# A change to a kernel

A Trainium2 kernel in Tile. Each change is traced through the code before it is run; then its result is given, and at the end why.

## The inputs

From the reference program:

~~~python
D_MODEL = 1024
BATCH = 1
SEQ = 1024
DEPTH = 1
DEC_BATCH = 8
DEC_SEQ = 4
PAST_LEN = 8192
PAGE_SIZE = 128
A_WIDTH = D_MODEL // 2
A_GROUPS = 4
A_GROUP_DIM = A_WIDTH // A_GROUPS
CHUNK = 128
B_HEADS = 8
HEAD_DIM = 64
B_WIDTH = B_HEADS * HEAD_DIM
KV_HEADS = 2
GQA = B_HEADS // KV_HEADS
BLOCK = 64
N_SELECT = 16
WINDOW = 512
CMP_HIDDEN = HEAD_DIM
N_KV_SLOTS = 6
N_PAGED_SLOTS = 4
QBLOCK = 128
D_FF = ((8 * D_MODEL // 3) + 127) // 128 * 128
CONV_W = 3
EPS = 1e-6
NEG = -1e30
FORCE_SCORE = 1e4
PAD_POS = -(2 ** 30)
KV_COLS = N_KV_SLOTS * KV_HEADS * HEAD_DIM
IN_COLS = 2 * A_WIDTH + B_WIDTH + KV_COLS + 3 * B_HEADS + 2 * D_MODEL
SPLIT_IDX = (2 * A_WIDTH, 2 * A_WIDTH + B_WIDTH, 2 * A_WIDTH + B_WIDTH + KV_COLS,
             2 * A_WIDTH + B_WIDTH + KV_COLS + 3 * B_HEADS)
kernel_name = "hybrid_gmlp_nsa_convffn_adaln_step"
~~~

The reference program's inputs, by name, type and shape:

~~~text
x_prompt: float32 [1, 1024, 1024]
x_sample: float32 [8, 4, 1024]
cache_kv: float32 [1, 640, 128, 4, 2, 64]
state_kv_win: float32 [1, 8, 512, 2, 2, 64]
state_ffn_conv: float32 [1, 8, 2, 5632]
page_table: int32 [8, 64]
c_prompt: float32 [1, 1024]
c_sample: float32 [8, 1024]
w_ada: float32 [1, 1024, 6144]
b_ada: float32 [1, 6144]
g_norm1: float32 [1, 1024]
w_in: float32 [1, 1024, 4376]
ln_v_g: float32 [1, 512]
ln_v_b: float32 [1, 512]
w_spatial: float32 [1, 4, 128, 128]
b_spatial: float32 [1, 4, 128]
cmp_pe: float32 [1, 2, 64, 64]
cmp_w1: float32 [1, 2, 64, 64, 64]
cmp_b1: float32 [1, 2, 64]
cmp_w2: float32 [1, 2, 64, 64]
cmp_b2: float32 [1, 2, 64]
w_branch_a: float32 [1, 512, 1024]
w_branch_b: float32 [1, 512, 1024]
w_out: float32 [1, 1024, 1024]
g_norm2: float32 [1, 1024]
w_up: float32 [1, 1024, 5632]
w_conv: float32 [1, 3, 5632]
b_conv: float32 [1, 5632]
w_down: float32 [1, 2816, 1024]
g_final: float32 [1024]
~~~

## The kernel

This version passes the check below. Parts that the changes do not touch are left out, as marked.

~~~python
from contextlib import ExitStack
import concourse.bass as bass
import concourse.tile as tile
from concourse import mybir
F32 = mybir.dt.float32
F32R = mybir.dt.float32r
BF = mybir.dt.bfloat16
I32 = mybir.dt.int32
AF = mybir.ActivationFunctionType
OP = mybir.AluOpType
AX = mybir.AxisListType
PSUM = bass.MemoryType.PSUM
R = 1056
NP = 1024
CH = ((0, 384), (384, 768), (768, 1056))
HR, HB = 528, 264
# ... lines 17 to 19 left out
US = 2265
# ... lines 21 to 28 left out
class TP:
# ... lines 30 to 39 left out
    def release(self):
        self.pool.release()
def step_kernel(tc, A):
# ... lines 43 to 45 left out
    def mm(out, lhsT, rhs, start, stop, skip=False):
        m, n = lhsT.shape[-1], rhs.shape[-1] if len(rhs.shape) == 2 else rhs.shape[-1] * rhs.shape[-2]
        spent[0] += n * m * 4 / 128 if lhsT.dtype == F32 else n
        return pe.matmul(out, lhsT, rhs, start=start, stop=stop, skip_group_check=skip)
# ... lines 50 to 57 left out
    def new_pool(name, side=None):
        kw = {} if side is None else {"side": side}
        return TP(tc.alloc_tile_pool(name=name, bufs=1, reuse_waits="tile", **kw))
    dram = TP(tc.alloc_tile_pool(name="dram", bufs=1, space=bass.MemoryType.DRAM))
    def psum_pool(n):
        return TP(tc.alloc_tile_pool(name=f"psum{n}", bufs=1, reuse_waits="tile", space=PSUM))
    psum = psum_pool(0)
    def pA():
        return psum([128, 512], F32, "A", 4)
    def pT():
        return psum([128, 512], F32, "T", 2)
    def pU():
        return psum([128, 512], F32, "U", 2)
    def pD():
        return psum([128, 2, 512], F32, "D", 2)
    def pM():
# ... lines 74 to 76 left out
    S = new_pool("slots")
    NS = 24
    def slot(dt=F32):
        return S([128, R], dt, "S", NS)
    ident = C([128, 128])
    pool.memset(ident, 1.0)
    pool.affine_select(out=ident, in_=ident, pattern=[[-1, 128]], compare_op=OP.is_equal,
                       fill=0.0, base=0, channel_multiplier=1)
# ... lines 85 to 96 left out
    for kk in range(-3, 4):
        pool.affine_select(out=rep, in_=rep, pattern=[[-1, 128]], compare_op=OP.not_equal,
                           fill=1.0, base=32 * kk, channel_multiplier=1)
# ... lines 100 to 105 left out
    pool.affine_select(out=cmp01, in_=cmp01, pattern=[[128, 8], [-64, 16]], compare_op=OP.is_ge,
                       fill=0.0, base=1 - 64, channel_multiplier=1)
# ... lines 108 to 166 left out
    W = new_pool("weights", "right")
    wq, RAWS = sync, 4
    R1 = new_pool("r1", "right")
# ... lines 170 to 172 left out
    pool.affine_select(out=hblk, in_=hblk, pattern=[[-16, 2], [0, 64]], compare_op=OP.is_ge,
                       fill=0.0, base=0, channel_multiplier=1)
    pool.affine_select(out=hblk, in_=hblk, pattern=[[16, 2], [0, 64]], compare_op=OP.is_ge,
                       fill=0.0, base=15, channel_multiplier=-1)
    cT = R0([128, 8, 9])
    sync.dma_start(cT, A["cT"])
    X = R0([128, 8, R])
# ... lines 180 to 193 left out
    act.activation(th, cT, AF.Tanh, scale=0.5)
# ... lines 195 to 197 left out
    WP = 524
# ... lines 199 to 206 left out
        ps = bank()
# ... lines 208 to 214 left out
        pt = bank2()
# ... lines 216 to 260 left out
        roots.append(dve.scalar_tensor_tensor(y, t, 1.5, y, op0=OP.add, op1=OP.mult))
        return y
    def modulate(t, f, scale, shift, a, b, eng=dve):
        e = min(b, NP) - a
        act.activation(t[:, 0:e], t[:, 0:e], AF.Identity, scale=scale[:, f, 0:1], bias=shift[:, f, 0:1])
        if b > NP:
            ts = t[:, e:b - a].rearrange("p (b t) -> p b t", t=4)
            eng.tensor_tensor(ts, ts, scale[:, f, 1:9, None].to_broadcast([128, 8, 4]), op=OP.mult)
            eng.tensor_tensor(ts, ts, shift[:, f, 1:9, None].to_broadcast([128, 8, 4]), op=OP.add)
    def split(t, hi, lo):
        act.copy(hi, t)
        dve.tensor_tensor(lo, t, hi.bitcast(F32), op=OP.subtract)
# ... lines 273 to 287 left out
    def wload(src, n):
        raw = W([128, WP], F32, "raw", RAWS)[:, 0:n]
        wq.dma_start(raw, src)
        hi = W([128, WP], F32R, "hi", 4)[:, 0:n]
        lo = W([128, WP], F32R, "lo", 4)[:, 0:n]
        split(raw, hi, lo)
        return hi, lo
    def rows_weights(ch):
        return [wload(A["w_rows"][ch][:, p0 * 262:(p0 + 2) * 262], 524) for p0 in range(0, 8, 2)]
    half = lambda: slot()[:, 0:1024]
    early = {ch: ada_load(ch, half, 2, sync) for ch in (0, 2, 1, 3)}
    wr = rows_weights(2)
    x_stats(0)
    for n, ch in enumerate((0, 2, 1, 3)):
        if n < 2:
            x_stats(n + 1)
        for _ in ada_chunk(ch, early[ch], 2, lambda: slot()[:, 0:512], pU, pT):
            pass
# ... lines 306 to 312 left out
    w1s = [slot() for _ in range(4)]
    for i in range(4):
        sync.dma_start(w1s[i][:, 0:1024], A["w1"][:, i * 8:(i + 1) * 8].rearrange("p d c -> p (d c)"))
    pec = R1([128, 32, 2])
# ... lines 317 to 323 left out
    b2k = C2([128, 1])
    for h in range(2):
        act.dma_start(b2k[64 * h:64 * h + 64], A["b2"][0:64])
    b2v = C2([128, 2, 64])
    act.dma_start(b2v, bass.AP(tensor=A["b2"].tensor, offset=A["b2"].offset + 64, ap=[[0, 128], [0, 2], [1, 64]]))
    wq = act
    A1 = [mod_scale(1, 0, f, 4) for f in (0, 4)]
    B1 = mod[:, 0:8]
    hh = [slot(F32R) for _ in range(8)]
    hl = [slot(F32R) for _ in range(8)]
    def h_tile(k, a, b):
        t = xs[k][:, a:b]
        e = min(b, NP) - a
        if k % 3 == 1:
            act.activation(t[:, 0:e], t[:, 0:e], AF.Identity, scale=A1[k // 4][:, k % 4, 0:1], bias=B1[:, k, 0:1])
        else:
            dve.tensor_scalar(t[:, 0:e], t[:, 0:e], A1[k // 4][:, k % 4, 0:1], B1[:, k, 0:1], op0=OP.mult, op1=OP.add)
        if b > NP:
            ts = t[:, e:b - a].rearrange("p (b t) -> p b t", t=4)
            dve.tensor_tensor(ts, ts, A1[k // 4][:, k % 4, 1:9, None].to_broadcast([128, 8, 4]), op=OP.mult)
            dve.tensor_tensor(ts, ts, B1[:, k, 1:9, None].to_broadcast([128, 8, 4]), op=OP.add)
        hi = act.copy(hh[k][:, a:b], t)
        return hi, (pool if k % 3 == 2 else dve).tensor_tensor(hl[k][:, a:b], t, hh[k][:, a:b].bitcast(F32),
                                                                 op=OP.subtract)
    def weights_t(src, K):
        hi, lo = [], []
        for p0 in range(0, K, 4):
            n = min(4, K - p0)
            a, b = wload(src[:, p0 * 128:(p0 + n) * 128], n * 128)
            for i in range(n):
                hi.append(a[:, i * 128:(i + 1) * 128])
                lo.append(b[:, i * 128:(i + 1) * 128])
        return hi, lo
    def products(w, xh, xl, a, b, evac, behind=(), bank=pA):
        ps = bank()[:, 0:b - a]
        K = len(xh)
        for k in reversed(range(K)):
            with ExitStack() as queue:
                for step, ins in behind:
                    if K - 1 - k >= step:
# ... lines 364 to 368 left out
    def dense(src, K, xh, xl, evac, load_weights=weights_t):
        w = load_weights(src, K)
        for a, b in CH:
            products(w, xh, xl, a, b, evac)
    def after(t):
        dve.tensor_copy(t[0:1, 0:1], G[0:1, 6, 12:13])
        return t
# ... lines 376 to 382 stand in the diff
                hi.append(a[:, i * 262:(i + 1) * 262])
                lo.append(b[:, i * 262:(i + 1) * 262])
        banks = {}
        for tt, k in steps:
            n = 128 if tt < 8 else 32
            c0 = tt * 128
            x0 = min(c0, R - 128)
            if k == 0:
                banks[tt] = pA()[:, 0:262]
            ps = banks[tt]
            mm(ps, hh[k][:, x0:x0 + 128], hi[k], k == 0, False)
            mm(ps, hh[k][:, x0:x0 + 128], lo[k], False, False)
            mm(ps, hl[k][:, x0:x0 + 128], hi[k], False, k == 7)
            if k < 7:
                continue
            ps = ps[c0 - x0:128]
            dve.tensor_copy(G[0:n, tt, 6 * ch:6 * ch + 6], ps[:, 256:262])
            if ch < 2:
                if ch == 0 and tt in VD:
                    dve.tensor_copy(vn[tt][:, ch * 256:(ch + 1) * 256], ps[:, 0:256])
                else:
                    act.copy(vn[tt][:, ch * 256:(ch + 1) * 256], ps[:, 0:256])
# ... lines 405 to 411 stand in the diff
                if tt == 8:
                    dve.tensor_copy(vs_new[0:32], rk)
                continue
            if tt < 8:
                v = rk.rearrange("p (s h e d) -> p s h e d", s=2, h=2, e=2)
                for be in range(2):
                    for dh in range(2):
# ... lines 419 to 425 stand in the diff
    def w1(d, s):
        return w1s[d // 8][:, (d % 8) * 128 + 64 * s:(d % 8) * 128 + 64 * s + 64]
    b1t = C2([128, 1])
    pages, starts, freed = ([], [], []), [], {}
    def load_pages(items, after=None, share=(1, 4, 6), depth=2):
        for n in range(0, len(items), 4):
            i = items[n][2]
            own = 2 if share == "pool" and n == 12 else int(len(starts) % 8 in share) if share != "pool" else 0
            queue, kind = ((sync, mybir.EngineType.SP), (act, mybir.EngineType.Activation),
                           (pool, mybir.EngineType.Pool))[own]
            before = pages[own]
            def load():
                return nc.values_load_multi_w_load_instructions(
                    ptab[i // 64:i // 64 + 1, i % 64:i % 64 + 4], engines=[kind],
                    min_val=0, max_val=639, skip_runtime_bounds_check_because="the table was clamped on chip")[1]
            with ExitStack() as order:
                if len(before) >= depth:
                    order.enter_context(tc.issue_after(before[-depth].ins))
                if own and after is not None:
                    order.enter_context(tc.issue_after(after.ins))
                rs = load()
            for (dst, src, _), r in zip(items[n:n + 4], rs):
                d = queue.dma_start(dst, src[bass.ds(r, 1)].rearrange("g p c -> p (g c)"))
            before.append(d)
            starts.append(d)
    hidden = []
    paged = {}
    def compress_load(n):
# ... lines 454 to 461 stand in the diff
            compress_load(n)
        st, home = paged.pop(n)
        ps = pU()
        for d in range(32):
            for s in range(2):
                m = mm(ps[64 * s:64 * s + 64, 0:128], w1(d, s),
                       st[:, :, s * 128 + 4 * d:s * 128 + 4 * d + 4], d == 0, d == 31)
            if d == 0 and hidden:
# ... lines 470 to 476 stand in the diff
    def compress_end(m=None, bank=None):
# ... lines 478 to 493 stand in the diff
    pool.tensor_copy(xc[:, :, :, 32], pec)
    for c in range(3):
        with behind(last):
            for k in range(8):
                last = h_tile(k, *CH[c])
        rows(2, [(tt, k) for h in (range(4), range(4, 8)) for tt in range(3 * c, 3 * c + 3) for k in h])
    R0.release()
# ... lines 501 to 507 stand in the diff
    dve.memset(kcb, 0.0)
    vcb = C2([128, 4, 128])
    dve.memset(vcb, 0.0)
    ps = pU()
    for d in range(32):
        for s in range(2):
            mm(ps[64 * s:64 * s + 64, 0:33], w1(d, s), xc[:, d, s], d == 0, d == 31)
    dve.tensor_tensor(b1t, ps[:, 32:33], b1, op=OP.add)
    gp = R1([128, 32])
    act.activation(gp.rearrange("p (h n) -> p n h", h=2), ps[:, 0:32].rearrange("p (n h) -> p n h", h=2),
                   AF.Gelu_apprx_tanh, bias=b1t)
    pt = pT()
    for h in range(2):
        mm(pt[64 * h:64 * h + 64, 0:16], w2[0:64, 0], gp[0:64, 16 * h:16 * h + 16], True, True)
    for h in range(2):
        dve.tensor_scalar(kcb[64 * h:64 * h + 64, h], pt[64 * h:64 * h + 64, 0:16],
                          b2k[64 * h:64 * h + 64], None, op0=OP.add)
    pt = pT()
    mm(pt[0:32, 0:64], gp[64:128], w2[64:128, 1], True, True)
    vt = R1([32, 64])
    dve.tensor_tensor(vt, pt[0:32, 0:64], b2v[0:32, 0], op=OP.add)
    for j in range(4):
# ... lines 530 to 535 stand in the diff
    vn = [RV([128, 512]) for _ in range(8)] + [RV([32, 512])]
    lng = after(RV2([128, 512], F32, "sg", 2))
    lnb = after(RV2([128, 512], F32, "sg", 2))
    sync.dma_start(lng, bass.AP(tensor=A["ln"].tensor, offset=A["ln"].offset, ap=[[0, 128], [1, 512]]))
    sync.dma_start(lnb, bass.AP(tensor=A["ln"].tensor, offset=A["ln"].offset + 512, ap=[[0, 128], [1, 512]]))
    wspf = after(RV2([128, 512]))
    wsp = wspf.rearrange("p (g t) -> p g t", g=4)
    sync.dma_start(wsp, A["wspT"])
    pool.affine_select(out=wsp, in_=wsp, pattern=[[0, 4], [1, 128]], compare_op=OP.is_ge,
                       fill=0.0, base=0, channel_multiplier=-1)
    bspf = after(RV2([128, 512]))
    bsp = bspf.rearrange("p (g t) -> p g t", g=4)
    sync.dma_start(bsp, bass.AP(tensor=A["b_sp"].tensor, offset=A["b_sp"].offset,
                                ap=[[0, 128], [128, 4], [1, 128]]))
    wsp4 = RV2([32, 4, 4])
    for b in range(8):
        sync.dma_start(wsp4[4 * b:4 * b + 4], A["wspT"][0:4, :, 0:4])
    wsps = RV2([32, 4, 8, 4])
# ... lines 554 to 564 stand in the diff
        n = 128 if tt < 8 else 32
        st = RV2([128, 6], F32, "bn", 2)[0:n]
        dve.bn_stats(st, vn[tt])
        dve.bn_aggr(mv[0:n, tt], st)
    vv = C2([128, 9])
    dve.tensor_scalar(vv, mv[:, :, 1], EPS, None, op0=OP.add)
    y = newton_rsqrt(vv, 9)
    for tt in range(9):
        n = 128 if tt < 8 else 32
        dve.tensor_scalar(vn[tt], vn[tt], mv[0:n, tt, 0:1], y[0:n, tt:tt + 1],
                          op0=OP.subtract, op1=OP.mult)
        dve.tensor_tensor(vn[tt], vn[tt], lng[0:n], op=OP.mult)
        dve.tensor_tensor(vn[tt], vn[tt], lnb[0:n], op=OP.add)
    sync.dma_start(A["o_vch"], vn[8])
    act.activation(G[:, 0:8], G[:, 0:8], AF.Tanh, scale=0.5)
    act.activation(G[0:32, 8], G[0:32, 8], AF.Tanh, scale=0.5)
    dve.tensor_scalar(G[:, 0:8], G[:, 0:8], 0.5, 0.5, op0=OP.mult, op1=OP.add)
# ... lines 582 to 593 stand in the diff
        dense(A["w_t"][j], 8, hh, hl,
              lambda a, b, ps, u=u: act.activation(u[:, a:b], ps, AF.Gelu_apprx_tanh))
        for s in range(3):
            w = 512 if s < 2 else 32
            ps = pT()
            tmp = RV2([128, 512], F32, "sg", 2)
# ... lines 600 to 603 left out
                                  ps.rearrange("p (i t) -> p i t", t=128),
                                  bsp[:, j, None, :].to_broadcast([128, 4, 128]), op=OP.add)
            else:
                mm(ps[:, 0:32], vn[8][:, 128 * j:128 * j + 128], wsps[:, j].rearrange("p b t -> p (b t)"), True, True)
                dve.tensor_tensor(tmp[:, 0:32].rearrange("p (b t) -> p b t", t=4),
                                  ps[:, 0:32].rearrange("p (b t) -> p b t", t=4),
# ... lines 610 to 618 stand in the diff
    QB = C2([128, 8, 2, 4, 4])
    dve.memset(QB, 0.0)
    k_new = C2([128, 2, 32])
    def query(j):
        q = slot()
        dense(A["w_t"][4 + j], 8, hh, hl,
              lambda a, b, ps, t=q: act.mul(t[:, a:b], ps, 0.125))
        for h in range(2):
            dve.tensor_copy(QB[64 * h:64 * h + 64, :, h, :, j],
# ... lines 628 to 642 stand in the diff
    YCW = C2([128, 2, 128])
    def small(w, tag, bufs):
        return C2([128, w], F32, tag, bufs)
    def blocks(gr, bank):
        pt = bank()
        mm(pt[:, 0:24], bt_sel[0:32, gr], G[0:32, 8], True, True)
        gt = small(24, "sm24", 1).rearrange("p (a h) -> p a h", h=8)
        dve.tensor_tensor(gt, pt[:, 0:24].rearrange("p (b h) -> p b h", h=8),
                          head01[:, None, :].to_broadcast([128, 3, 8]), op=OP.mult)
        dve.tensor_reduce(GR[:, gr], gt, axis=AX.X, op=OP.add)
        g4 = small(4, "pg", 1)
        dve.tensor_scalar(g4, cg4, GR[:, gr, 1:2], None, op0=OP.mult)
        ps = bank()
        for i in range(4):
            b = 4 * gr + i
            mm(ps[32 * i:32 * i + 32, 0:128], QB[:, b].rearrange("p h t g -> p (h t g)"), kc_of(b), True, True)
        nm = small(1, "ps", 3)
        dve.tensor_reduce(nm, ps[:, 0:128], axis=AX.X, op=OP.max, negate=True)
        p = small(128, "pa", 3)
        su = small(1, "ps", 3)
        act.activation(p, ps[:, 0:128], AF.Exp, bias=nm, accum_out=su)
        r = small(1, "ps", 3)
# ... lines 665 to 667 left out
        yield US * 6
        pt = bank()
        mm(pt[:, 0:4], rep, g4, True, True)
        dve.tensor_copy(GS[:, 4 * gr:4 * gr + 4], pt[:, 0:4])
        pt = bank()
        mm(pt[:, 0:128], grp, p, True, True)
        MA = small(128, "pa", 3)
# ... lines 675 to 677 left out
        m8 = small(8, "m8", 2)
        dve.max(m8, wk)
        dve.match_replace(wk, m8, wk, -1.0)
        m8 = small(8, "m8", 2)
# ... lines 682 to 685 left out
        pt = bank()
        pe.transpose(pt[:, 0:128], p, ident)
        pct = small(128, "pa", 3)
        act.copy(pct, pt[:, 0:128])
        yield US * 8
        pt = bank()
# ... lines 692 to 696 left out
        po = bank()
        for i in range(4):
            mm(po[32 * i:32 * i + 32, 0:128], pct[:, 32 * i:32 * i + 32], vc_of(4 * gr + i), True, True)
        oc = small(128, "pa", 3)
        dve.tensor_scalar(oc, po[:, 0:128], GR[:, gr, 0:1], None, op0=OP.mult)
        yield US * 2.5
# ... lines 703 to 727 stand in the diff
    KH, KL = [], []
    def key_tiles(j):
        k0, k1 = slot(F32R), slot(F32R)
        l0, l1 = slot(F32R), KX([128, NP], F32R) if j else slot(F32R)
        f = kr_of[j][:, 0:NP]
        for h, k, l in ((0, k0, l0), (1, k1, l1)):
            own, other = slice(64 * h, 64 * h + 64), slice(64 - 64 * h, 128 - 64 * h)
            act.copy(k[own, 0:NP], f[own])
            act.copy(k[other, 0:NP], f[own])
            dve.tensor_tensor(l[own, 0:NP], f[own], k[own, 0:NP].bitcast(F32), op=OP.subtract)
            dve.tensor_copy(l[other, 0:NP], l[own, 0:NP].bitcast(F32))
        KH.append((k0, k1))
        KL.append((l0, l1))
    def queries(i, l):
        c0 = 128 * i
        qs = slot(F32R)
        dve.tensor_copy(qs[0:1, 0:1], l[0:1, 0:1].bitcast(F32))
        for j in range(4):
            q = qt[j][:, c0:c0 + 128]
            for h in range(2):
                own, other = slice(64 * h, 64 * h + 64), slice(64 - 64 * h, 128 - 64 * h)
                c = (4 * h + j) * 128
                act.copy(qs[own, c:c + 128], q[own])
                dve.tensor_tensor(qs[other, c:c + 128], q[own], qs[own, c:c + 128].bitcast(F32), op=OP.subtract)
        return qs
    key_tiles(0)
    key_tiles(1)
    qt = [slot() for _ in range(4)]
    for j in range(4):
        sync.dma_start(qt[j], q_d[j])
    VV = [slot(), slot()]
# ... lines 759 to 769 stand in the diff
    uses = []
    def page_buffer():
        n = len(uses)
        uses.append(None)
        assert n < 4 or uses[n - 4] is not None
        return n, R3S([128, 4, 4, 256], F32, f"st{n % 4}", 1), uses[n - 4] if n >= 4 else None
    YS = R3([128, 8, 32])
    near = {}
    def near_scores(gr):
        use, st, _ = page_buffer()
        st = st.rearrange("p a b c -> p (a b c)")
        wk = st[:, 0:2048].rearrange("p (b n) -> p b n", b=4)
        wv = st[:, 2048:4096].rearrange("p (b k c) -> p b k c", b=4, c=128)
# ... lines 783 to 785 left out
        ps = pM()
# ... lines 787 to 789 left out
        pt = pM()
        for i in range(4):
            mm(pt[32 * i:32 * i + 32, 0:32], QB[:, 4 * gr + i].rearrange("p h t g -> p (h t g)"), k_new[:, 1], True, True)
# ... lines 793 to 797 left out
        dve.tensor_reduce(nm, s, axis=AX.X, op=OP.max, negate=True)
# ... lines 799 to 803 left out
    def near_turn(gr):
        use, wv, s = near[gr]
        pst = R3([128, 640], F32, "pst", 2)
        pt = pM()
        for k in range(4):
            turned_by(pt[:, 128 * k:128 * k + 128], s[:, 128 * k:128 * k + 128])
        act.copy(pst[:, 0:512], pt)
        pt = pM()
# ... lines 812 to 815 left out
    def near_values(gr):
        use, wv, pst = near.pop(gr)
        po = pM()
# ... lines 819 to 824 left out
        uses[use] = act.copy(ow, po[:, 0:128])
        yield US * 2.5
        pt = pM()
# ... lines 828 to 830 left out
    def sel_scores(n):
        b, u = n // 4, n % 4
        if u == 0:
            sel_state[b] = (R3([128, 4], F32, "nm4", 2), R3([128, 4], F32, "s4", 2), [])
        nm4, s4, outs = sel_state[b]
        qb = QB[:, b].rearrange("p h t g -> p (h t g)")
        use, st, after = page_buffer()
        load_pages([(st[:, c, k], A["psel"], b * 64 + 16 * c + 4 * u + k) for c in range(4) for k in range(4)],
# ... lines 839 to 841 left out
        if u == 0:
            w = 544
            pt = pM()
            for c in range(4):
                mm(pt[32 * c:32 * c + 32, 0:32], qb, k_new[:, 0], True, True)
            dve.tensor_tensor(s[:, 512:544], pt[:, 0:32], new_sel[:, b], op=OP.add)
        ps = pM()
# ... lines 849 to 857 left out
        pt = pM()
# ... lines 859 to 879 left out
    def sel_merge(b):
        nm4, s4, outs = sel_state[b]
# ... lines 882 to 886 left out
        pt = pM()
# ... lines 888 to 891 left out
        act.activation(f, nm4, AF.Exp, scale=-1.0, bias=nM)
        sf = R3([128, 4], F32, "sm4", 4)
        dve.tensor_tensor(sf, s4, f, op=OP.mult)
# ... lines 895 to 897 left out
        pt = pM()
# ... lines 899 to 907 left out
        pt = pM()
# ... lines 909 to 911 left out
    def ada_late():
        ch = next(ada_next)
        use, st, _ = page_buffer()
        st = st.rearrange("p a b c -> p (a b c)")
# ... lines 916 to 928 left out
        ps = pM()
# ... lines 930 to 947 left out
        pt = pM()
# ... lines 949 to 957 left out
    def scores(n, branch, heads):
        i, j = units[n]
        qs = tile_of[i][0]
        m4, s4, probs = state[n]
        first, nk = span_of(i, branch)
        ps = pD()
# ... lines 964 to 991 left out
    def attend(n):
        if n >= len(units):
            return []
        i, _ = units[n]
        state[n] = R3([128, 2, 2], F32, "m4", 4), R3([128, 2, 2], F32, "s4a", 4), {}
        return [lambda b=b, hs=hs: scores(n, b, hs) for b in range(2) for hs in (((0,), (1,)) if i >= 4 else ((0, 1),))]
    def turn(n):
        if not 0 <= n < len(units):
            return []
        i, _ = units[n]
# ... lines 1002 to 1029 left out
    def norm(n):
        i, j = units[n]
        s4 = state[n][1]
# ... lines 1033 to 1037 left out
    def values(n):
        i, j = units[n]
        _, _, probs, f = state.pop(n)
# ... lines 1041 to 1057 left out
    def later(steps, wait):
        pending.append([spent[0] + wait, steps])
    def advance(p):
        wait = next(p[1], None)
        if wait is None:
# ... lines 1063 to 1069 left out
    def deal():
        nonlocal m
        one_more()
        if begin is not None and m < 33 and spent[0] >= max(begin + m * every, turned_at[0] + US * 1.2 if m else 0):
            m += 1
            sel_step(m - 1)
    def hurry():
        advance(min(pending, key=lambda p: p[0]))
    held, turned, turned_at = {}, {}, [0]
    def sel_step(m):
        if m:
            while m - 1 not in turned:
                hurry()
            use, st, _ = held.pop(m - 1)
            sel_values(m - 1, use, st, turned.pop(m - 1))
            if m % 4 == 0:
                later(sel_merge(m // 4 - 1), US * 2.5)
        if m < 32:
            held[m] = sel_scores(m)
            turned_at[0] = float("inf")
            def turning():
                turned[m] = sel_turn(m, held[m][2])
                turned_at[0] = spent[0]
                yield from ()
            later(turning(), US * 3)
    UNIT, SEL = 1504, 6400
    every = UNIT * sum(i + 2 + min(i + 1, 5) for i, _ in units[2:]) // 32 + SEL
    begin, m = None, 0
    ya, ah, al = [], [], []
    def ya_load():
        for i in (0, 2):
            use, st, _ = page_buffer()
            st = st.rearrange("p a b c -> p (a b c)")[:, 0:2 * R].rearrange("p (j r) -> p j r", r=R)
            sync.dma_start(st, ya_d[i:i + 2].rearrange("j p r -> p j r"))
            ya.extend([st[:, 0], st[:, 1]])
            uses[use] = ()
        use, st, _ = page_buffer()
        st = st.rearrange("p a b c -> p (a b c)").rearrange("p (m c) -> p m c", c=512)
        sync.dma_start(st, A["w_ba"].rearrange("m p c -> p m c"))
        return st
    def ya_split(j):
        a, l = slot(F32R), slot(F32R)
        split(ya[j], a, l)
        ah.append(a)
        al.append(l)
    def near_turning(gr):
        near_turn(gr)
        yield from ()
    def step(n):
        nonlocal begin, wba
        ds, gs = attend(n), turn(n - 1)
        if n % 4 == 2 and n + 2 < len(units):
            later(qtile(units[n + 2][0]), 0)
        if ds:
            deal()
            ds.pop(0)()
        deal()
        if n >= 2:
            while tile_of[units[n - 2][0]][1] is None:
                hurry()
            values(n - 2)
        if gs:
            norm(n - 1)
        if n == 2:
            begin = spent[0]
        if n in (2, 6):
            near_scores(n // 4)
            later(near_turning(n // 4), US * 4.5)
        if n in (3, 7):
            later(near_values(n // 4), 0)
            one_more()
        rounds = max((len(gs) + 1) // 2, len(ds), 1)
        if n % 4 == 1 and n < 32:
            later(ada_late(), US * 2.5)
        if n >= len(units):
            for j in range(4)[2 * (n - len(units)):2 * (n - len(units)) + 2]:
                ya_split(j)
        for r in range(rounds):
            for _ in range(2):
                deal()
                if gs:
                    gs.pop(0)()
# ... lines 1152 to 1171 stand in the diff
            m += 1
            sel_step(m - 1)
        ma = []
        def branch_a(m, bank):
            w = slot(F32R)
            split(wba[:, m], w[:, 0:512], w[:, 512:1024])
            w = [[w[:, c + 128 * k:c + 128 * k + 128] for k in range(4)] for c in (0, 512)]
            t = slot()
            dve.tensor_copy(t[0:1, 0:1], al[3].bitcast(F32)[0:1, R - 1:R])
            sync.dma_start(t, sig_d[m])
            for a, b in CH:
                products(w, ah, al, a, b,
                         lambda a, b, ps, t=t: dve.tensor_tensor(t[:, a:b], t[:, a:b], ps, op=OP.mult), bank=bank)
                for _ in range(3):
                    one_more()
            ma.append(t)
        for m in range(3):
            branch_a(m, pM)
        while pending:
            hurry()
    psum.release()
    psum = psum_pool(2)
    for gr in range(2):
        for j in range(4):
            for h in range(2):
                own = slice(64 * h, 64 * h + 64)
                dve.tensor_tensor(
                    qt[j][own, NP + 16 * gr:NP + 16 * gr + 16].rearrange("p (b t) -> p b t", t=4),
                    YS[own, 4 * gr:4 * gr + 4].rearrange("p b (h t g) -> p b h t g", h=2, t=4)[:, :, h, :, j],
                    YCW[own, gr].rearrange("p (b h t g) -> p b h t g", b=4, h=2, t=4)[:, :, h, :, j], op=OP.add)
    yh, yl = [], []
    for m in range(3, 8):
        branch_a(m, pA)
    R3S.release()
    R3.release()
    KX.release()
    C2.release()
    W = new_pool("weights3", "right")
    def raw_load(src, late=lambda t: t):
        t = late(W([128, 512], F32, "raw", 6))[:, 0:src.shape[1]]
        sync.dma_start(t, src)
        return t
    def weights(src, K, late=lambda t: t):
        w = [], []
        for k in range(0, K, 4):
            hi, lo = parts(raw_load(src[:, 128 * k:128 * min(k + 4, K)], late))
            w[0].extend(hi)
            w[1].extend(lo)
        return w
    def parts(x):
        n = x.shape[1]
        hi, lo = (W([128, 512], F32R, tag, 4)[:, 0:n] for tag in ("hi", "lo"))
        split(x, hi, lo)
        return [[t[:, c:c + 128] for c in range(0, n, 128)] for t in (hi, lo)]
    N2 = new_pool("n2")
    R4 = new_pool("r4")
    for j in range(4):
        a, l = slot(F32R), slot(F32R)
        split(qt[j], a, l)
        yh.append(a)
        yl.append(l)
    mh = [R4([128, R], F32R) for _ in range(8)]
    ml = [R4([128, R], F32R) for _ in range(8)]
    late = []
    for m in range(8):
        t = slot()
        dve.tensor_copy(t[0:1, 0:1], yl[3].bitcast(F32)[0:1, R - 1:R])
        sync.dma_start(t, sig_d[8 + m])
        def evac(a, b, ps, t=t, m=m):
            ins = dve.tensor_tensor(t[:, a:b], t[:, a:b], ps, op=OP.mult)
            pool.tensor_tensor(t[:, a:b], ma[m][:, a:b], t[:, a:b], op=OP.add)
            late.append(lambda: split(t[:, a:b], mh[m][:, a:b], ml[m][:, a:b]))
            if len(late) > 1:
                with tc.issue_after(ins.ins):
                    late.pop(0)()
        dense(A["w_bb"][m], 4, yh, yl, evac, weights)
    late.pop()()
# ... lines 1249 to 1301 left out
    T2, T3, T1 = ([R5([128, R], F32R) for _ in range(4)] for _ in range(3))
# ... lines 1303 to 1309 left out
    def half_products(w, x, banks, behind=(), start=True):
        steps = list(behind)
        for c in range(2):
            with ExitStack() as queue:
                for step, ins in behind:
                    if c >= step:
                        queue.enter_context(tc.issue_after(ins.ins))
                for k in range(4):
                    hi, lo = (x[k][:, HR * i + HB * c:HR * i + HB * c + HB] for i in range(2))
                    ps = banks[c][:, 0:HB]
                    mm(ps, w[0][k], hi, start and k == 0, False, not start)
                    mm(ps, w[0][k], lo, False, False, not start)
                    mm(ps, w[1][k], hi, False, k == 3, not start)
# ... lines 1323 to 1345 left out
    def first_products(j, behind=()):
        t = slot()
        X = [pA(), pA()]
# ... lines 1349 to 1354 left out
    def pair_weights(j):
        a11, a12, a21, a22 = (raw_load(A["w_up"][n][:, c:c + 512]) for n in (j, 22 + j) for c in (0, 512))
# ... lines 1357 to 1360 left out
        s1, s2, s3, s4 = t0[:, 0:512], t0[:, 512:1024], t1[:, 0:512], t1[:, 512:1024]
# ... lines 1362 to 1370 left out
    def pair(j, cst, raws, sums, add_up, begun=None):
        (a11, a12, a22), (s1, s2, s3, s4) = raws, sums
# ... lines 1373 to 1376 left out
        def product(w, x, X, start=True):
# ... lines 1378 to 1385 left out
        S, Z = [pT(), pT()], [pU(), pU()]
        if begun is None:
            X = [pA(), pA()]
            product(a11, BS[0:4], X)
            p1 = part_of(ug, 2)
# ... lines 1391 to 1403 left out
            end = parts(s4)
            half_products(end, B22, Z, (), False)
            add(ua, 1, Z, half_of(ua))
        else:
            p1, u3 = part_of(begun, 0), part_of(begun, HR)
# ... lines 1409 to 1411 left out
            if j:
                product(s1, T1, Z)
                product(s3, T3, S, False)
                other = p1
            else:
                S, Z = Z, S
                product(s3, T3, S)
                other = half_of(ua)
            for c, c0, n in [(c, c0, n) for _, c, c0, n in pieces(ua, 1)]:
                dve.tensor_tensor(u3(c, c0, n), by4(S[c][:, c0:c0 + n], n), other(c, c0, n), op=OP.add)
            if j == 0:
                Z = [pT(), pT()]
                product(s1, T1, Z)
            add(ug, 1, Z, u3)
            X = [pA(), pA()]
            product(a22, T4, X)
            add(ug, 0, X, u3)
            end = parts(s4)
# ... lines 1430 to 1435 left out
        sa, sg = (t[:, 1026:1026 + 48].rearrange("p (b t) -> p b t", t=6)[:, :, 0:4] for t in (a, g))
# ... lines 1437 to 1445 left out
    T4, B22, F = [], [], []
# ... lines 1447 to 1450 left out
    def sums_of(k):
        h2_tile(k, *done)
        h2_tile(4 + k, *done)
        f = slot()
        F.append((f[:, 0:HR], f[:, HR:R]))
        dve.tensor_tensor(F[k][0], b2(4 + k), b2(k), op=OP.subtract)
        dve.tensor_tensor(F[k][1], F[k][0], b1(k), op=OP.add)
        turned(F[k][1], T2[k])
    loaded = [pair_weights(0)]
    begun = [first_products(0, [(1, m1), (0, m1), (1, m2)])]
# ... lines 1461 to 1481 left out
    for n, j in enumerate(PAIRS):
        end = pair(j, *(pair_weights(j) if j else loaded[0]), begun[j] if j < len(begun) else None)
# ... lines 1484 to 1492 left out
    def ff_pair(c):
        (a, b), k0 = CH[c], len(ff[c])
        w = b - a
        for k in (k0, k0 + 1):
            home = (0 if k < 6 else 1, 2 if k < 6 else 0 if k < 16 else 1, 0 if k < 6 else 1 if k < 16 else 2)[c]
            t = R6([128, 768], F32R, "ff", 16) if home == 1 else R6B([128, 768], F32R, "ff", 6) if home else slot(F32R)
            hi, lo = t[:, 0:w], t[:, 384:384 + w]
# ... lines 1500 to 1504 left out
    def down(m, f, ps, k0, k1, behind=()):
# ... lines 1506 to 1531 left out
    for n, (a, b) in enumerate(CH):
# ... lines 1533 to 1537 left out
        banks = {}
# ... lines 1539 to 1593 left out
def layouts(np, i):
# ... lines 1595 to 1605 left out
    def stat(a):
        K, M = a.shape
        return a.reshape(K // 128, 128, M // 128, 128).transpose(2, 1, 0, 3).reshape(M // 128, 128, K)
    f["w_t"] = stat(wt)
    rows = []
    data = [v[:, 0:256], v[:, 256:512], kv[:, 0:256], np.concatenate([kv[:, 384:512], kv[:, 640:768]], 1)]
# ... lines 1612 to 1643 left out
def kernel(**inputs):
# ... lines 1645 to 1658 left out
    rows, kt = r["o_rows"], r["o_k"]
# ... lines 1660 to 1669 left out
~~~

## The check

Each version is built for the chip and then run in the instruction-level simulator with its race detector on. The run must end, and the outputs must be finite and agree with the reference within bounds. A version can fail by a data race, a semaphore race, a deadlock, NaN or inf, wrong values, a read of memory that it has not written, or a refusal by the build. The simulator fills memory that was never written with NaN and refuses most reads of bytes that still belong to an earlier tile. Tile gives a tile its slot at its first write; tiles of one tag take their slots in the order in which the code first writes them, while other ready work may be reordered; a deadlock over slots is found when the kernel is built. The race detector takes semaphore waits and drains, with what follows from them, as order. Queue order serves between TensorE's matmuls and transposes, except in the row-tile case below; on another engine it does not order a compute instruction's write after an earlier compute instruction's read, whatever the distance. It also counts as data races, when nothing orders them, two engines on one PSUM bank and 32-partition quadrant, reads included; two matmuls from different row tiles of one tiling mode into one bank and quadrant; and two Pool instructions in which different Q7 cores both read or both write the same 16 partitions, the cores being counted from each operand's start partition. A wait on an engine's compute instruction covers its earlier compute instructions. Most reads of SBUF or PSUM bytes last written under another tensor's name are refused, padding included.

## Change 1, to the kernel above

~~~diff
--- before.py
+++ after.py
@@ -376,7 +376,13 @@
     G = C2([128, 9, 24])
     vs_new = C2([128, 256])
     dve.memset(vs_new, 0.0)
-    def rows(ch, steps=[(tt, k) for tt in range(9) for k in range(8)]):
+    def rk_home():
+        t = slot()
+        return [t[:, 256 * i:256 * i + 256] for i in range(4)]
+    late_rk = []
+    def tiles_of(a, b):
+        return [(tt, k) for tt in range(a, b) for k in range(8)]
+    def rows(ch, steps=tiles_of(0, 9), own=True):
         hi, lo = [], []
         for a, b in wr:
             for i in range(2):
@@ -405,7 +411,9 @@
                 if ch == 1:
                     act.activation(vn[tt], vn[tt], AF.Gelu_apprx_tanh)
                 continue
-            rk = R1([128, 256], F32, "rk", 3)[0:n]
+            if not own and not late_rk:
+                late_rk.extend(rk_home())
+            rk = (R1([128, 256], F32, "rk", 3) if own else late_rk.pop(0))[0:n]
             act.copy(rk, ps[:, 0:256])
             pool.dma_start(A["o_rows"][ch - 2][c0:c0 + n], rk)
             if ch == 3:
@@ -419,7 +427,7 @@
                         (dve if dh else pool).tensor_copy(
                             xb[64 * dh:64 * dh + 64, :, :, 2 * tt + be, :].rearrange("p d s h -> p s h d"),
                             v[64 * be:64 * be + 64, :, :, dh, :])
-    LATE = 9
+    LATE = 8
     KC, VC = slot(), slot()
     kc_of = lambda b: KC[:, b * 128:(b + 1) * 128]
     vc_of = lambda b: VC[:, b * 128:(b + 1) * 128]
@@ -454,8 +462,7 @@
         b, half = n // 2, n % 2
         home = "b" if n >= LATE and n % 2 else "a"
         st = (R2B if home == "b" else PG)([128, 32, 256], F32, "st", 1)
-        load_pages([(st[:, i], A["pcmp"], b * 64 + half * 32 + i) for i in range(32)], freed.get(home),
-                   () if n == 5 else (1, 4, 6))
+        load_pages([(st[:, i], A["pcmp"], b * 64 + half * 32 + i) for i in range(32)], freed.get(home))
         paged[n] = st, home
     def compress(n):
         if n not in paged:
@@ -470,7 +477,7 @@
                 compress_end(m)
         return n, ps, home
     def compress_act(n, ps, home):
-        g = small(128, "pa", 3).rearrange("p (h c) -> p h c", h=2) if n == 15 else PG([128, 2, 64], F32, "g", 1)
+        g = small(128, "pa", 3).rearrange("p (h c) -> p h c", h=2) if n >= 14 else PG([128, 2, 64], F32, "g", 1)
         freed[home] = act.activation(g.rearrange("p h n -> p n h"), ps[:, 0:128].rearrange("p (n h) -> p n h", h=2),
                                      AF.Gelu_apprx_tanh, bias=b1t)
         hidden.append((n, g))
@@ -478,16 +485,15 @@
         n, g = hidden.pop()
         b, half = n // 2, n % 2
         q0 = 64 * half
-        pt = (bank or (pT if n >= 14 else pU))()
+        pt = (bank or pU)()
         with behind([m] if m else []):
             for h in range(2):
                 mm(pt[64 * h:64 * h + 64, 0:64], w2[:, 0], g[:, h], True, True)
             for h in range(2):
                 mm(pt[q0:q0 + 64, 64 + 64 * h:128 + 64 * h], g[:, h], w2[:, 1], True, True)
-        with tc.high_priority() if n >= 14 else ExitStack():
-            dve.tensor_scalar(kc_of(b)[:, 64 * half:64 * half + 64], pt[:, 0:64], b2k, None, op0=OP.add)
-            dve.tensor_tensor(vc_of(b)[q0:q0 + 64], pt[q0:q0 + 64, 64:192],
-                              b2v[q0:q0 + 64].rearrange("p h d -> p (h d)"), op=OP.add)
+        dve.tensor_scalar(kc_of(b)[:, 64 * half:64 * half + 64], pt[:, 0:64], b2k, None, op0=OP.add)
+        dve.tensor_tensor(vc_of(b)[q0:q0 + 64], pt[q0:q0 + 64, 64:192],
+                          b2v[q0:q0 + 64].rearrange("p h d -> p (h d)"), op=OP.add)
     last = []
     xc = R1([128, 32, 2, 33])
     xb = xc[:, :, :, 0:32].rearrange("p d s (n h) -> p d s n h", h=2)
@@ -501,7 +507,8 @@
     PG = new_pool("pages")
     with behind(last):
         wr = rows_weights(3)
-    rows(3)
+    compress_load(0)
+    rows(3, tiles_of(0, 3))
     wr = rows_weights(0)
     first = compress(0)
     kcb = C2([128, 2, 16])
@@ -530,6 +537,7 @@
         dve.tensor_tensor(vcb[32 * j:32 * j + 32, j].rearrange("p (h d) -> p h d", h=2),
                           vt[:, None, :].to_broadcast([32, 2, 64]), hblk, op=OP.mult)
     compress_act(*first)
+    compress_load(1)
     R1.release()
     RV = new_pool("rv", "right")
     RV2 = new_pool("rv2", "right")
@@ -554,11 +562,19 @@
     for g in range(4):
         dve.tensor_tensor(wsps[:, g], wsp4[:, g, None, :].to_broadcast([32, 8, 4]),
                           tri32[0:32].rearrange("p (b t) -> p b t", t=4), op=OP.mult)
-    rows(0)
+    def step(n, ahead=1):
+        compress_act(*compress(n))
+        if n + ahead < 16:
+            compress_load(n + ahead)
+    rows(0, tiles_of(0, 5))
+    step(1)
+    rows(0, tiles_of(5, 9))
     wr = rows_weights(1)
-    compress_act(*compress(1))
-    rows(1)
-    compress_act(*compress(2))
+    step(2)
+    rows(1, tiles_of(0, 5))
+    step(3)
+    rows(1, tiles_of(5, 9))
+    step(4)
     mv = RV2([128, 9, 2])
     dve.memset(mv, 1.0)
     for tt in range(9):
@@ -582,12 +598,6 @@
     dve.tensor_scalar(G[0:32, 8], G[0:32, 8], 0.5, 0.5, op0=OP.mult, op1=OP.add)
     sig_d = dram([16, 128, R])
     stored = []
-    def merge_gate(j, sg):
-        dense(A["w_t"][10 + j], 8, hh, hl,
-              lambda a, b, ps, sg=sg: act.activation(sg[:, a:b], ps, AF.Tanh, scale=0.5))
-        dve.tensor_scalar(sg, sg, 0.5, 0.5, op0=OP.mult, op1=OP.add)
-        stored.append(pool.dma_start(sig_d[j], sg))
-        return sg
     ya_d = dram([4, 128, R])
     for j in range(4):
         u = slot()
@@ -610,9 +620,9 @@
                                   bsp[:, j, None, 0:4].to_broadcast([128, 8, 4]), op=OP.add)
             uc = u[:, 512 * s:512 * s + w]
             pool.tensor_tensor(uc, uc, tmp[:, 0:w], op=OP.mult)
-        sync.dma_start(ya_d[j], u)
-        if j % 2:
-            compress_act(*compress(3 + j // 2))
+        pool.dma_start(ya_d[j], u)
+        if j < 3:
+            step(5 + j)
     RV2.release()
     RV.release()
     q_d = dram([4, 128, R])
@@ -628,15 +638,6 @@
                             q[64 * h:64 * h + 64, NP:R].rearrange("p (b t) -> p b t", t=4))
         pool.dma_start(q_d[j], q)
     kr_of = []
-    def key(j):
-        kr = slot()
-        kr_of.append(kr)
-        dense(A["w_t"][8 + j], 8, hh, hl, lambda a, b, ps, t=kr: act.copy(t[:, a:b], ps))
-        dve.tensor_copy(k_new[:, j], kr[:, NP:R])
-        pool.dma_start(A["o_k"][j], kr)
-        if j == 1:
-            for b in range(8):
-                pool.dma_start(A["o_wsk"][b][:, 508:512], kr[:, NP + 4 * b:NP + 4 * b + 4])
     GR = C2([128, 2, 3])
     GS = C2([128, 8])
     MB = C2([128, 8, 32])
@@ -703,25 +704,165 @@
         pt = bank()
         mm(pt[:, 0:128], oc, ident, True, True)
         dve.tensor_copy(YCW[:, gr], pt[:, 0:128])
-    first_blocks = blocks(0, pT)
-    fill = [lambda j=j: query(j) for j in range(4)] + [lambda j=j: merge_gate(j, slot()) for j in range(16)]
-    fill += [lambda j=j: key(j) for j in range(2)]
-    fill = iter(fill)
-    R2B = new_pool("r2b")
-    n = 5
-    for k in range(1, 20):
-        next(fill)()
-        if k in (12, 14, 16, 18):
-            next(first_blocks, None)
-        if k in (2, 4, 6, 9, 11, 13, 15, 17, 19):
-            compress_act(*compress(n))
-            n += 1
-    for n in (14, 15):
-        compress_load(n)
-    for f in fill:
-        f()
+    R2B = new_pool("r2b", "right")
+    wr = rows_weights(3)
+    compress_load(9)
+    rows(3, tiles_of(3, 9), False)
+    step(8, 2)
+    query(0)
+    step(9, 2)
+    step(10, 2)
+    query(1)
+    step(11, 2)
+    query(2)
+    step(12, 2)
+    step(13, 2)
+    GATES = [(10 + 2 * i, 11 + 2 * i) for i in range(8)]
+    first_half = lambda t: t[:, 0:HR]
+    second_half = lambda t: t[:, HR:R]
+    B11 = [(first_half(hh[k]), first_half(hl[k])) for k in range(4)]
+    B12 = [(second_half(hh[k]), second_half(hl[k])) for k in range(4)]
+    B21 = [(first_half(hh[k]), first_half(hl[k])) for k in range(4, 8)]
+    B22 = [(second_half(hh[k]), second_half(hl[k])) for k in range(4, 8)]
+    def pair_load(m, n):
+        raws = []
+        for j, c in ((m, 0), (m, 512), (n, 0), (n, 512))[0:2 if n is None else 4]:
+            t = W([128, WP], F32, "raw", RAWS)[:, 0:512] if j == m else TR([128, 512], F32, "raw", 2)
+            wq.dma_start(t, A["w_t"][j][:, c:c + 512])
+            raws.append(t)
+        return raws
+    def weight_parts(x):
+        hi, lo = (W([128, WP], F32R, tag, 4)[:, 0:512] for tag in ("hi", "lo"))
+        split(x, hi, lo)
+        return [[t[:, c:c + 128] for c in range(0, 512, 128)] for t in (hi, lo)]
+    def half_products(w, x, banks, start=True):
+        for c in range(2):
+            for k in range(4):
+                hi, lo = (t[:, HB * c:HB * c + HB] for t in x[k])
+                ps = banks[c][:, 0:HB]
+                mm(ps, w[0][k], hi, start and k == 0, False, not start)
+                mm(ps, w[0][k], lo, False, False, not start)
+                end = mm(ps, w[1][k], hi, False, k == 3, not start)
+        return end
+    def quarters(t, half):
+        return [t[:, HR * half + HB * c:HR * half + HB * c + HB] for c in range(2)]
+    def add_to(out, banks, other):
+        for o, ps, p in zip(out, banks, other):
+            dve.tensor_tensor(o, ps[:, 0:HB], p, op=OP.add)
+    def lead(a, t, g, kind):
+        X = [pA(), pA()]
+        end = half_products(weight_parts(a[0]), B11, X)
+        for o, ps in zip(quarters(g, 0), X):
+            act.copy(o, ps[:, 0:HB])
+        yield end
+        end = half_products(weight_parts(a[1]), B21, X, False)
+        for o, ps in zip(quarters(t, 0), X):
+            act.activation(o, ps[:, 0:HB], AF.Tanh, scale=0.5) if kind else act.copy(o, ps[:, 0:HB])
+        yield end
+    begun = []
+    def begin(i):
+        begun.append((slot(), slot()))
+        for _ in lead(pair_load(GATES[i][0], None), *begun[i], 1):
+            pass
+    begin(0)
+    step(14, 2)
+    PG.release()
+    TL = new_pool("tl")
+    step(15)
+    R2B.release()
+    TR = new_pool("tr", "right")
+    wq = sync
+    query(3)
+    compress_end()
+    begin(1)
+    turned_parts = [(TL if i < 7 else TR)([128, R], F32R) for i in range(12)]
+    T2, T3, T4 = turned_parts[0:4], turned_parts[4:8], turned_parts[8:12]
+    both = lambda ts: [(first_half(t), second_half(t)) for t in ts]
+    def temp(i):
+        return (TL if i == 3 else TR)([128, HR], F32, "sum", 1 if i == 3 else 3)
+    def parts_into(x, hi, lo):
+        act.copy(hi, x)
+        dve.tensor_tensor(lo, x, hi.bitcast(F32), op=OP.subtract)
+    f32 = lambda x: (x[0].bitcast(F32), x[1].bitcast(F32))
+    def sums_of(k):
+        (h11, l11), (h12, l12), (h21, l21), (h22, l22) = (f32(x[k]) for x in (B11, B12, B21, B22))
+        f0, f1, d, e = (temp(i) for i in range(4))
+        pool.tensor_tensor(d, l22, l12, op=OP.subtract)
+        dve.tensor_tensor(f0, h22, h12, op=OP.subtract)
+        dve.tensor_tensor(f0, f0, d, op=OP.add)
+        dve.tensor_tensor(f1, f0, h11, op=OP.add)
+        dve.tensor_tensor(f1, f1, l11, op=OP.add)
+        parts_into(f1, *both(T2)[k])
+        pool.tensor_tensor(e, h21, f1, op=OP.subtract)
+        pool.tensor_tensor(e, e, l21, op=OP.add)
+        parts_into(f0, *both(T3)[k])
+        parts_into(e, *both(T4)[k])
+    def last_sum(k):
+        (h11, l11), (h12, l12) = (f32(x[k]) for x in (B11, B12))
+        g, d = temp(0), temp(1)
+        pool.tensor_tensor(d, l12, l11, op=OP.subtract)
+        dve.tensor_tensor(g, h12, h11, op=OP.subtract)
+        dve.tensor_tensor(g, g, d, op=OP.add)
+        parts_into(g, *B12[k])
+    def pair(m, n, kind, begun=None):
+        a11, a12, a21, a22 = pair_load(m, n)
+        s1, s2, s3, s4 = (temp(i)[:, 0:512] for i in range(4))
+        pool.tensor_tensor(s1, a21, a22, op=OP.add)
+        pool.tensor_tensor(s2, s1, a11, op=OP.subtract)
+        pool.tensor_tensor(s3, a11, a21, op=OP.subtract)
+        pool.tensor_tensor(s4, a12, s2, op=OP.subtract)
+        if begun:
+            t, g = begun
+            ahead = iter(())
+        else:
+            t, g = slot(), slot()
+            ahead = lead((a11, a12), t, g, kind)
+        next(ahead, None)
+        p1 = quarters(g, 0)
+        S, Z = [pT(), pT()], [pU(), pU()]
+        half_products(weight_parts(s2), both(T2), S)
+        add_to(quarters(t, 1), S, p1)
+        next(ahead, None)
+        half_products(weight_parts(s3), both(T3), S, False)
+        add_to(quarters(g, 1), S, p1)
+        half_products(weight_parts(s1), B12, Z)
+        add_to(quarters(g, 1), Z, quarters(g, 1))
+        half_products(weight_parts(a22), both(T4), S, False)
+        add_to(quarters(g, 0), S, p1)
+        half_products(weight_parts(s4), B22, Z, False)
+        add_to(quarters(t, 1), Z, quarters(t, 1))
+        if kind:
+            act.activation(g, g, AF.Tanh, scale=0.5)
+            act.activation(second_half(t), second_half(t), AF.Tanh, scale=0.5)
+            for j, x in ((m, t), (n, g)):
+                dve.tensor_scalar(x, x, 0.5, 0.5, op0=OP.mult, op1=OP.add)
+                stored.append(pool.dma_start(sig_d[j - 10], x))
+        return t, g
+    sig_d = dram([16, 128, R])
+    stored = []
+    for k in range(4):
+        sums_of(k)
+    begin(2)
+    for k in range(4):
+        last_sum(k)
+    small_steps = [blocks(0, pA), blocks(1, pA)]
+    for i, (m, n) in enumerate(GATES):
+        pair(m, n, 1, begun[i] if i < 3 else None)
+        if i:
+            next(small_steps[i > 4], None)
+    kr_of = pair(8, 9, 0)
+    for j, kr in enumerate(kr_of):
+        dve.tensor_copy(k_new[:, j], kr[:, NP:R])
+        pool.dma_start(A["o_k"][j], kr)
+    for b in range(8):
+        pool.dma_start(A["o_wsk"][b][:, 508:512], kr_of[1][:, NP + 4 * b:NP + 4 * b + 4])
     for b in range(8):
         pool.dma_start(A["o_wsv"][b][508:512], vs_new[4 * b:4 * b + 4, 128:256])
+    for x in small_steps:
+        for _ in x:
+            pass
+    TR.release()
+    TL.release()
     W.release()
     KX = new_pool("kx", "right")
     R3 = new_pool("r3", "right")
@@ -759,11 +900,7 @@
     for i in range(2):
         sync.dma_start(VV[i][:, 0:1024].rearrange("p (k c) -> p k c", c=256),
                        A["o_rows"][1][512 * i:512 * i + 512].rearrange("(k p) c -> p k c", p=128))
-    compress_act(*compress(14))
     q_first = queries(TILES[0], KL[0][0])
-    compress_act(*compress(15))
-    R2B.release()
-    PG.release()
     psum.release()
     psum = psum_pool(1)
     R3S = new_pool("r3s")
@@ -1152,20 +1289,12 @@
             deal()
             if ds:
                 ds.pop(0)()
-        if n == 0:
-            while hidden:
-                hurry()
-            later(blocks(1, pM), 0)
         if n == len(units) - 1:
             wba = ya_load()
     wba = None
     with tc.manual_schedule(engines={mybir.EngineType.PE}):
         later(qtile(TILES[0]), 0)
         one_more()
-        def ending():
-            compress_end(None, pM)
-            yield from ()
-        later(ending(), US)
         for n in range(len(units) + AHEAD):
             step(n)
         while m < 33:
~~~

### Trace

1. Hunks in order.
- `rows` gains `own`, `rk_home` and `late_rk` (tag "S" slots), plus `tiles_of`; its default is still all nine tiles.
- `rk` comes from R1 or from a quarter of a slot.
- `LATE` goes from 9 to 8, and the `n == 5` share case is dropped.
- `compress_act` takes `g` from tag "pa" for n >= 14. `compress_end` uses pU and loses its priority.
- `compress_load(0)` comes before `rows(3, tiles_of(0, 3))`, and `compress_load(1)` after `compress_act(*first)`.
- rows(0) and rows(1) are split around steps 1 to 4.
- `merge_gate` and `key` go, and `ya_d` is stored from pool.
- The fill loop is replaced by `rows(3, tiles_of(3, 9), False)`, steps 8 to 15, queries, and a seven-product block scheme over pools TL and TR (banks A, T, U).
- Late compress calls, the releases and `blocks(1, pM)` leave the later phases.

2. Page buffers. Does every load land in a live pool? Steps 1 to 7 each load n+1 into PG, so `step(7)` loads 8, and `home` is "a" because 8 is even. `compress_load(9)` meets `n >= LATE and n % 2`, so it goes to R2B, which the line before created. `step(8, 2)` loads 10 into "a", `step(9, 2)` loads 11 into "b", and `step(13, 2)` loads 15 into "b". `step(14, 2)` has 16 < 16 false. `PG.release()` follows `step(14, 2)`, whose matmuls read 14, and within it `compress_end(m)` consumes 13's `g` in PG. For 14 and 15 `g` is in C2. R2B is released after step 15. The order is sound.

3. Slots, NS = 24. hh and hl take 16, KC and VC 2, w1s 4: 22. The late rows need six quarters, so two homes: 24. `query(0)` then takes a home back once its output DMA is done. `begin(0)` takes two while w1s is still read, again 24. After `step(15)` the four w1s slots free up. `query(3)`, `begin(1)` and `begin(2)` then ask for 1, 2 and 2, and the query's slot returns after its store. At the peak 18 + 6 = 24. No slot waits on a later instruction here.

4. Late rows, values of `rk`. `late_rk.pop(0)` gives 256 columns; tt = 3 to 6 use the first home, 7 and 8 the second. For tt = 8, `[0:n]` keeps 32 partitions, and `vs_new[0:32]` is copied before the `o_wsv` stores. The V rows reach `o_rows` before the VV load in program order. That part holds.

5. Late rows, the other output. `rows` also writes the gates, whatever `own` is: `dve.tensor_copy(G[0:n, tt, 6 * ch:6 * ch + 6], ps[:, 256:262])`. For ch = 3 that is G columns 18 to 23, and the four chunks together fill the 24 columns of `G = C2([128, 9, 24])`. Who reads G between the two parts of chunk 3?
- `rows(3, tiles_of(0, 3))` writes columns 18:24 of tt = 0, 1, 2 only.
- rows(0) and rows(1) write columns 0:6 and 6:12 of all nine; rows(2) wrote 12:18.
- After the layer-norm statistics, the unchanged lines run: `act.activation(G[:, 0:8], G[:, 0:8], AF.Tanh, scale=0.5)`, the same for `G[0:32, 8]`, then the `0.5, 0.5` tensor_scalar.
- Only after the loop over j, the releases and `R2B = new_pool(...)` comes `rows(3, tiles_of(3, 9), False)`.

So the Tanh on `G[:, 0:8]` reads columns 18:24 for tt = 3 to 7, which is 5 x 6 = 30 elements on every partition, and the second reads six more for tt = 8 on 32 partitions. None has a writer earlier in the program.

6. Could something have written those bytes under G's name? The lines after G's creation are printed: the memset there is `dve.memset(vs_new, 0.0)`, not G. `after` only reads `G[0:1, 6, 12:13]`, a chunk 2 column. Could scheduling move the late copies forward? They come later in the code and write bytes that the Tanh reads and rewrites, so the tracked dependency makes them wait for it. The order is fixed on every schedule: unwritten read, then write.

7. What follows if that read were let through? The late copies replace the bad contents by raw `ps[:, 256:262]`, never passed through the sigmoid. `blocks` then uses `G[0:32, 8]`, whose columns 18:24 are raw gate values for all decode rows, in `gt` and `GR`. Values would differ from the reference too, but later.

8. Block algebra. lead gives P1 = a11·B11 in g's first half and P1 + a12·B21 in t's. T3 = B22 - B12, T2 = T3 + B11, and `e` is B21 - T2. S = s2·T2, then + s3·T3, then + a22·T4; with p1 the three reads give U2, U3 and the lower left result. Z = s1·(B12 - B11), then + s4·B22. t's second half becomes U2 + P5 + P3, g's U3 + P5. All four blocks are right. The in-place write of B12 by `last_sum` comes after `query(3)` and `sums_of`, and `begin(2)` uses only B11 and B21.

9. PSUM for those sums. S is read by DVE between groups and extended with `start` False; no other first matmul touches the T or U banks in between, as `blocks` uses pA. The PSUM page of the Trainium skill says a matmul without the first flag adds where the bit is set, and DVE reads do not clear bits. This closes.

10. Names. `begin`, `step`, `half_products`, `pair`, `T2` and `B22` are rebound later in the function, after the last use of the new ones. The doubled `sig_d` leaves a first DRAM tile with no writer or reader among the printed lines; all users of `sig_d` see the second.

11. Spaces. TL holds 7 x 4224 + 2112 = 31,680 bytes per partition, where PG's "st" held 32,768. TR holds 5 x 4224 + 3 x 2112 + 2 x 2048 = 31,552, below R2B's 32,768. Neither grows past the buffer it follows.

12. Weighing. The one fault found is certain: the sigmoid over G now runs before six of the nine tiles of chunk 3 have written their gate columns. It is met at the first Tanh on G, before the wrong gate values can reach an output. A report as NaN on the way, or as wrong values if the read is tolerated, is the lesser chance. The forecast is a read of memory that was never written.

Verdict before the run: it reads memory that it has not written, or goes out of bounds (chance of passing: 4 in 100).

### Result

The version read memory that it had not written, or went out of bounds.

~~~text
RuntimeError: Attempt to read data for sbuf tensor t170_589 (id: 161) accessed memory that's partially uninitialized
~~~

## Trying a fix

Steps 5 and 6 of the trace already found this fault. The message names only `t170_589`, id 161, which is likely G: no printed line maps the name. "Partially uninitialized" fits its columns 18:24, missing for tt = 3 to 8. The sigmoid must follow the late rows.

~~~diff
--- before.py
+++ after.py
@@ -593,8 +593,4 @@
         dve.tensor_tensor(vn[tt], vn[tt], lnb[0:n], op=OP.add)
     sync.dma_start(A["o_vch"], vn[8])
-    act.activation(G[:, 0:8], G[:, 0:8], AF.Tanh, scale=0.5)
-    act.activation(G[0:32, 8], G[0:32, 8], AF.Tanh, scale=0.5)
-    dve.tensor_scalar(G[:, 0:8], G[:, 0:8], 0.5, 0.5, op0=OP.mult, op1=OP.add)
-    dve.tensor_scalar(G[0:32, 8], G[0:32, 8], 0.5, 0.5, op0=OP.mult, op1=OP.add)
     sig_d = dram([16, 128, R])
     stored = []
@@ -709,4 +705,8 @@
     compress_load(9)
     rows(3, tiles_of(3, 9), False)
+    act.activation(G[:, 0:8], G[:, 0:8], AF.Tanh, scale=0.5)
+    act.activation(G[0:32, 8], G[0:32, 8], AF.Tanh, scale=0.5)
+    dve.tensor_scalar(G[:, 0:8], G[:, 0:8], 0.5, 0.5, op0=OP.mult, op1=OP.add)
+    dve.tensor_scalar(G[0:32, 8], G[0:32, 8], 0.5, 0.5, op0=OP.mult, op1=OP.add)
     step(8, 2)
     query(0)
~~~

All 24 columns of the nine tiles are written before the four moved lines, and the first printed reader of finished gates, `blocks`, runs later. No tile or slot is added, and the failing version already got through the build. What remains is a fault that the early stop hid, in the block products, the reused pools or the page loads; the sums and the slot counts come out right on paper, so a pass is the likelier end. Chance of passing: 80 in 100.

The patched version passed the check.

The pass confirms that writing all of chunk 3's gate columns before the sigmoid removes the refusal; that the refused tensor was G follows, since only the G lines moved. The patch cures the fault; in this form the columns that were written earlier also wait for the late rows before their sigmoid. It gives up the sigmoid's early place, beside the layer norm. Any place between the late rows and the first use of `blocks` would do as well. The patched version was not run on a chip.

## Why change 1 failed

The deciding rule comes from the check: most reads of memory that was never written are refused, the Tanh's read of G here among them. Nothing fills G beforehand, so every element of G has to be written by its chunk's `rows` call before an instruction that reads it runs. Before the change, `rows(3)` covered all nine tiles ahead of the Tanh.

A chip would be harmed too (not run): the code shows the late copies overwriting G with raw values that never pass the sigmoid, and `blocks` carries those of tt = 8 into `gt` and `GR`.

The trace in hindsight. Steps 5 and 6 decided it, and both hold: `own` does not gate the write to G, and the dependency on the same bytes fixes the order on every schedule.

One slip, without weight: step 2 says that the line before `compress_load(9)` created R2B, but `wr = rows_weights(3)` stands between them.

Step 7 named a second consequence, raw gates reaching `gt` and `GR`; the patched version does not have it, since its Tanh follows all nine tiles. That version keeps the page buffers, slots, block products and pool sizes of steps 2, 3, 8, 9 and 11, and the check found no fault in them; the pass says nothing of a chip.

To carry over. When a loop that fills several tensors is split and part of it is moved later, list every tensor the body writes, side outputs included, and check that no reader of what the moved part writes, whole-tensor readers included, now lies between the two parts.
